# A change to a kernel

A Trainium2 kernel in Tile. Each change is traced through the code before it is run; then its result is given, and at the end why.

## The inputs

From the reference program:

~~~python
D_MODEL = 1024
BATCH = 1
SEQ = 256
DEPTH = 2
GRID_W = 64
CTX_LEN = 256
EPS = 1e-6
MLSTM_HEADS = 8
MLSTM_DQK = 64
MLSTM_DV = 64
MLSTM_CONV = 3
MLSTM_CHUNK = 64
DIFF_HEADS = 4
DIFF_DQK = 64
DIFF_DV = 128
ROPE_BASE = 10000.0
Q_BLOCK = 128
CONV_WIDTH = 31
D_FF = 2816
N_EXPERTS = 8
TOP_K = 2
D_FF_EXPERT = 2816
MOE_BLOCK = 128
MQK = MLSTM_HEADS * MLSTM_DQK
MV = MLSTM_HEADS * MLSTM_DV
MG = 4 * MLSTM_HEADS
DQK = DIFF_HEADS * 2 * DIFF_DQK
DVW = DIFF_HEADS * DIFF_DV
OFF_MQ = 0
OFF_MK = OFF_MQ + MQK
OFF_MV = OFF_MK + MQK
OFF_MO = OFF_MV + MV
OFF_MG = OFF_MO + MV
OFF_DQ = OFF_MG + MG
OFF_DK = OFF_DQ + DQK
OFF_DV = OFF_DK + DQK
IN0_WIDTH = OFF_DV + DVW
MIX0_WIDTH = MV + DVW
kernel_name = 'hybrid_mlstm_diffattn_conformer_moe_dit'
F32 = jnp.float32
~~~

The reference program's inputs, by name, type and shape:

~~~text
x: float32 [1, 256, 1024]
c: float32 [1, 1024]
ctx: float32 [1, 256, 1024]
c_ctx: float32 [1024]
l0_mod_w: float32 [1024, 6144]
l0_mod_b: float32 [6144]
l0_mix_pre_g: float32 [1024]
l0_mix_post_g: float32 [1024]
l0_w_in: float32 [1024, 3616]
l0_mlstm_gate_b: float32 [32]
l0_mlstm_conv_w: float32 [3, 1024]
l0_mlstm_norm_g: float32 [512]
l0_lambda_q1: float32 [64]
l0_lambda_k1: float32 [64]
l0_lambda_q2: float32 [64]
l0_lambda_k2: float32 [64]
l0_diff_norm_g: float32 [512]
l0_w_out: float32 [1024, 1024]
l0_ffn_pre_g: float32 [1024]
l0_ffn_post_g: float32 [1024]
l0_ffn_w1: float32 [1024, 2816]
l0_ffn_w3: float32 [1024, 2816]
l0_ffn_w2: float32 [2816, 1024]
l1_mod_w: float32 [1024, 6144]
l1_mod_b: float32 [6144]
l1_mix_pre_g: float32 [1024]
l1_mix_post_g: float32 [1024]
l1_conv_pw1_w: float32 [1024, 2048]
l1_conv_pw1_b: float32 [2048]
l1_conv_dw_w: float32 [31, 1024]
l1_conv_dw_b: float32 [1024]
l1_conv_ln_g: float32 [1024]
l1_conv_ln_b: float32 [1024]
l1_conv_pw2_w: float32 [1024, 1024]
l1_conv_pw2_b: float32 [1024]
l1_ffn_pre_g: float32 [1024]
l1_ffn_post_g: float32 [1024]
l1_router_w: float32 [1024, 8]
l1_moe_w1: float32 [8, 1024, 2816]
l1_moe_w3: float32 [8, 1024, 2816]
l1_moe_w2: float32 [8, 2816, 1024]
~~~

## The kernel

This version passes the check below. Parts that the changes do not touch are left out, as marked.

~~~python
import math
from contextlib import ExitStack
import numpy as np
import concourse.bass as bass
import concourse.tile as tile
from concourse import mybir
from concourse._compat import with_exitstack
F32 = mybir.dt.float32
F32R = mybir.dt.float32r
I32 = mybir.dt.int32
U32 = mybir.dt.uint32
AF = mybir.ActivationFunctionType
ALU = mybir.AluOpType
AX = mybir.AxisListType
P = 128
D = 1024
KT = D // P
T = 256
TT = T // P
S = 512
DFF = 2816
NE = 8
EPS = 1e-6
NEG = -1.0e30
LAM_INIT = 0.8 - 0.6 * math.exp(-0.3 * 0)
UW = 2048
NPE = 2
def _const_layout():
    names = [
        ("ident", 128),
        ("tri", 128),
        ("iota", 128),
        ("bsel", 96),
        ("div", 1),
        ("iota8", 8),
        ("cos", 256),
        ("sin", 256),
        ("mask", 512),
    ]
    off, o = {}, 0
    for n, w in names:
        off[n] = (o, w)
        o += w
    return off, o
CST, CST_W = _const_layout()
CST_A = CST["cos"][0]
CST_B = CST["mask"][0]
def _constants():
    c = np.zeros((P, CST_W), np.float32)
    def put(n, a):
        o, w = CST[n]
        c[: a.shape[0], o : o + w] = a
    p = np.arange(P)
    put("ident", np.eye(P, dtype=np.float32))
    mf = np.where(p[:, None] <= p[None, :], 0.0, NEG).astype(np.float32)
    mb = np.where(p[:, None] >= p[None, :], 0.0, NEG).astype(np.float32)
    put("mask", np.concatenate([mf, mf, mb, mb], 1))
    f32 = np.float32
    inv = (f32(10000.0) ** (-np.arange(0, 32, 2, dtype=f32) / f32(32))).astype(f32)
    t = np.arange(T)
    row, col = (t // 64).astype(f32), (t % 64).astype(f32)
    d = p % 64
    ang = np.where(
        (d < 32)[:, None], row[None, :] * inv[d % 16][:, None], col[None, :] * inv[d % 16][:, None]
    ).astype(f32)
    put("cos", np.cos(ang).astype(f32))
    put("sin", np.where((p % 32 < 16)[:, None], -np.sin(ang), np.sin(ang)).astype(f32))
    put("tri", (p[:, None] < p[None, :]).astype(np.float32))
    put("iota", np.broadcast_to(p[None, :].astype(np.float32), (P, P)))
    b = np.zeros((P, 8, 12), np.float32)
    for k in range(4):
        b[:64, k, 2 * k] = 1.0
        b[64:, k, 2 * k + 1] = 1.0
        b[:, 4 + k, 8 + k] = 1.0
    put("bsel", b.reshape(P, 96))
    dv = np.zeros((P, 1), np.float32)
    dv[:8], dv[8:12] = 1.0 / 64, 1.0 / 128
    put("div", dv)
    put("iota8", np.broadcast_to(np.arange(8, dtype=np.float32)[None, :], (P, 8)))
    return c
def _col_layout():
# ... lines 82 to 93 left out
COL, COL_W = _col_layout()
def _columns(i):
    c = np.zeros((P, COL_W), np.float32)
    def put(n, a):
        o, w = COL[n]
        c[: a.shape[0], o : o + w] = a
    def v(a):
        a = np.asarray(a).reshape(-1)
        return a.reshape(-1, P).T
    put("c", np.concatenate([v(i["c"]), v(i["c_ctx"])], 1))
    put("modb0", v(i["l0_mod_b"]))
    put("modb1", v(i["l1_mod_b"]))
    for n, k in (
        ("g00", "l0_mix_pre_g"), ("p00", "l0_mix_post_g"), ("g01", "l0_ffn_pre_g"), ("p01", "l0_ffn_post_g"),
# ... lines 108 to 110 left out
    ):
        put(n, v(i[k]))
    w = np.asarray(i["l0_mlstm_conv_w"])
    put("convw", np.stack([v(w[j]) for j in range(3)], 2).reshape(P, 24))
    w = np.asarray(i["l1_conv_dw_w"])
    put("dww", np.stack([v(w[j]) for j in range(31)], 2).reshape(P, 248))
    gb = np.zeros((P, 1), np.float32)
    b = np.asarray(i["l0_mlstm_gate_b"])
    for q in range(4):
        gb[32 * q : 32 * q + 8, 0] = b[8 * q : 8 * q + 8]
    put("gb", gb)
    put("lam", np.stack([np.asarray(i["l0_lambda_" + n]) for n in ("q1", "k1", "q2", "k2")], 1))
    r = np.asarray(i["l1_router_w"])
    put("rw", r.reshape(KT, P, NE).transpose(1, 0, 2).reshape(P, 64))
    return c
def _weights(i):
    us = []
    idx = {}
    def add(key, a):
        idx[key] = len(us)
        us.append(np.asarray(a).reshape(P, -1))
    def wst(w, c0):
        return w[:, c0 : c0 + 256].reshape(KT, P, 2, P).transpose(1, 2, 0, 3)
    def wst8(w, c0):
        return w[:, c0 : c0 + 256].reshape(KT, P, 256).transpose(1, 0, 2)
    def tst(w, k0, c0, n=512):
        nk = UW // n
        return w[k0 * P : (k0 + nk) * P, c0 : c0 + n].reshape(nk, P, n).transpose(1, 0, 2)
# ... lines 139 to 178 left out
def _unit_index():
    z = np.zeros((), np.float32)
    def s(*sh):
        return np.broadcast_to(z, sh)
    i = {
        "l0_mod_w": s(D, 6 * D), "l1_mod_w": s(D, 6 * D), "l0_w_in": s(D, 3616), "l0_w_out": s(D, D),
        "l0_ffn_w1": s(D, DFF), "l0_ffn_w3": s(D, DFF), "l0_ffn_w2": s(DFF, D),
        "l1_conv_pw1_w": s(D, 2 * D), "l1_conv_pw2_w": s(D, D),
        "l1_moe_w1": s(NE, D, DFF), "l1_moe_w3": s(NE, D, DFF), "l1_moe_w2": s(NE, DFF, D),
    }
    return _weights_index(i)
def _weights_index(i):
    us, idx = _weights(i)
    return idx, len(us)
@with_exitstack
def build(ctx: ExitStack, tc: tile.TileContext, d, unit, dbg=None):
    nc = tc.nc
    dbg = dbg or (lambda *a: None)
    sb = ctx.enter_context(tc.tile_pool(name="sb", bufs=1))
    ps = ctx.enter_context(tc.tile_pool(name="ps", bufs=4, space=bass.MemoryType.PSUM))
    ctr = [0]
    def nm(s):
        ctr[0] += 1
        return f"{s}_{ctr[0]}"
    pools = {}
    L0 = {"U8": 3, "W8": 7, "MR": 1, "jk": 1, "eT": 1, "ssm": 1, "cT": 1, "NMh": 1, "NMl": 1, "cst2": 1, "maskr": 1}
    L1 = {"raw2": 2, "whi2": 2, "wlo2": 2, "B8": 7, "oh": 1, "oht": 2}
    RING = {"raw": 4, "whi": 4, "wlo": 4}
    pos_ = {"raw": 0, "whi": 0, "wlo": 0}
    def tl(shape, tag, dt=F32, bufs=1):
        pool = sb
        for n, tags in (("l0", L0), ("l1", L1)):
            if tag in tags:
                pool, bufs = pools[n], tags[tag]
        return pool.tile(shape, dt, tag=tag, name=nm(tag), bufs=RING.get(tag, bufs))
    HW_ = UW // 2
    def ring(tag, dt=F32, w=UW):
        n2 = L1[tag + "2"] if "l1" in pools else 0
        q = pos_[tag] % (RING[tag] + n2)
        pos_[tag] += 1
        return tl([P, w], tag if q < RING[tag] else tag + "2", dt)
    def open_pool(n):
        pools[n] = tc.tile_pool(name=n, bufs=1)
        guard = pools[n]
        pools[n] = guard.__enter__()
        return guard
    def pm(tag="mm"):
        return ps.tile([P, 512], F32, tag=tag, name=nm(tag))
    V, A, G, PE = nc.vector, nc.scalar, nc.gpsimd, nc.tensor
    def mm(out, lhsT, rhs, start, stop):
        PE.matmul(out, lhsT, rhs, start=start, stop=stop)
    def f(ap):
        return ap.bitcast(F32)
    guard = open_pool("l0")
    xt = tl([P, TT, D], "x")
    cxt = tl([P, TT, D], "W8")
    cst = tl([P, CST_A], "cst")
    cst2 = tl([P, CST_B - CST_A], "cst2")
    col = tl([P, COL_W], "col")
    mask0 = tl([P, 512], "cv", bufs=2)
    nc.sync.dma_start(col, d["cols"])
    nc.sync.dma_start(cst, d["cst"][:, :CST_A])
    nc.sync.dma_start(xt, d["x"].rearrange("(t p) d -> p t d", p=P))
    def late_loads():
        nc.sync.dma_start(cst2, d["cst"][:, CST_A:CST_B])
        nc.sync.dma_start(mask0, d["cst"][:, CST_B:])
    def K(n, a=0, b=None):
        o, w = CST[n]
        src, o = (cst, o) if o < CST_A else (cst2, o - CST_A)
        return src[:, o + a : o + (w if b is None else b)]
    def C(n, a=0, b=None):
        o, w = COL[n]
        return col[:, o + a : o + (w if b is None else b)]
    ident = K("ident")
    one = tl([P, P], "one")
    V.memset(one, 1.0)
    mhalf = tl([P, 8], "mhalf")
    V.memset(mhalf, -0.5)
# ... lines 257 to 259 left out
    def raw(key):
        t = ring("raw")
        nc.sync.dma_start(t, d["w"][unit[key]])
        return t
    def split(key):
        return halves(raw(key))
    def halves(r):
        out = []
        for q in range(2):
            rq = r[:, HW_ * q : HW_ * q + HW_]
            hi = ring("whi", F32R, HW_)
            lo = ring("wlo", F32R, HW_)
            A.copy(hi, rq)
            V.tensor_tensor(lo, rq, f(hi), ALU.subtract)
            out.append((hi, lo))
        return out
    def by_k(half, n):
        return [t.rearrange("p (k c) -> p k c", k=n) for t in half]
    def hilo(src, hi, lo):
        A.copy(hi, src)
        V.tensor_tensor(lo, src, f(hi), ALU.subtract)
    sc = tl([P, 16], "sc")
    sct = tl([P, 16], "sct")
# ... lines 283 to 285 left out
    scb = tl([P, KT, 32], "scb")
    V.tensor_copy(scb[:, :, 0:16], sc[:, 0:8].unsqueeze(2).to_broadcast([P, KT, 16]))
    V.tensor_copy(scb[:, :, 16:32], sc[:, 8:16].unsqueeze(2).to_broadcast([P, KT, 16]))
    modc = [tl([P, 48], "modc0"), tl([P, 48], "modc1")]
    modx = tl([P, 16], "modx")
    def mod_finish(l, g, pr):
        rt = tl([P, 512], "cv", bufs=2)
        A.copy(rt, pr)
        pt = pm("aux")
        for b in range(4):
            PE.transpose(pt[:, P * b : P * b + P], rt[:, P * b : P * b + P], ident)
        v = pt.rearrange("p (b c i) -> p b c i", b=4, c=4)
        w = slice(16 * g, 16 * g + 16)
        mb = C("modb%d" % l)[:, w].rearrange("p (c b) -> p b c", b=4)
        V.tensor_tensor(modc[l][:, w].rearrange("p (c b) -> p b c", b=4), v[:, :, :, 0], mb, ALU.add)
        if l == 0 and g == 0:
            V.tensor_tensor(modx.rearrange("p (c b) -> p b c", b=4), v[:, :, :, 16], mb, ALU.add)
    def mod_steps(l, g):
        pr = pm("mm")
        for k in range(KT):
            r = raw(("mod", l, g, k))
            for c in range(4):
                mm(pr[32 * c : 32 * c + 32, :], scb[:, k, :], r[:, 512 * c : 512 * c + 512], k == 0, k == KT - 1)
            if k < KT - 1:
                yield
        mod_finish(l, g, pr)
        yield
    def mod_steps_v(l, g):
        acc = [tl([P, UW // 2], "pT", bufs=2) for _ in range(2)]
        for k in range(KT):
            r = raw(("mod", l, g, k))
            for h in range(2):
                rh = r[:, HW_ * h : HW_ * h + HW_]
                if k == 0:
                    V.tensor_scalar(acc[h], rh, sc[:, k : k + 1], None, ALU.mult)
                else:
                    V.scalar_tensor_tensor(acc[h], rh, sc[:, k : k + 1], acc[h], ALU.mult, ALU.add)
            if k < KT - 1:
                yield
        pr = pm("aux")
        for c in range(4):
            mm(pr[32 * c : 32 * c + 32, :], one[:, :32], acc[c // 2][:, 512 * (c % 2) : 512 * (c % 2) + 512], True, True)
        mod_finish(l, g, pr)
        yield
    background = []
    def fill(n=1000):
        while background and n > 0:
            if next(background[0], 0) == 0:
                background.pop(0)
            else:
                n -= 1
    def gain(g, scale):
        t = tl([P, 8], nm("gain"))
        V.scalar_tensor_tensor(t, scale, 1.0, g, ALU.add, ALU.mult)
        return t
    def rowb(colv, tag="gp"):
        t = tl([P, D], tag)
        for h in range(2):
            p_ = pm("aux")
            for k in range(4):
                PE.transpose(p_[:, P * k : P * k + P], colv[:, 4 * h + k : 4 * h + k + 1].to_broadcast([P, P]), ident)
            A.copy(t[:, 512 * h : 512 * h + 512], p_)
        return t
    def split_k(t):
        return [t[:, k, :] for k in range(t.shape[1])]
    def rstd_tok(ss, n, width):
        m = tl([P, n], nm("ms"))
        V.tensor_scalar(m, ss, 1.0 / width, EPS, ALU.mult, ALU.add)
        r = tl([P, n], nm("rs"))
        G.tensor_tensor(r, m, mhalf[:, :n], ALU.pow)
        return r
    def diag_rstd(src, t):
        ss = tl([P, 3], nm("ss"))
        for c in range(2):
            jk = tl([P, 512], "cvt", mybir.dt.bfloat16, bufs=2)
            A.activation(jk, src[:, t, 512 * c : 512 * c + 512], AF.Square, accum_out=ss[:, c : c + 1])
        V.tensor_tensor(ss[:, 2:3], ss[:, 0:1], ss[:, 1:2], ALU.add)
        r = rstd_tok(ss[:, 2:3], 1, D)
        dg = tl([P, P], "dg", bufs=2)
        V.tensor_scalar(dg, ident, r, None, ALU.mult)
        return dg
    def turn_norm(src, evac):
        dg = [diag_rstd(src, t) for t in range(TT)]
        for kp in range(KT // 2):
            pt = pm("aux")
            for j in range(2):
                for t in range(TT):
                    kk = P * (2 * kp + j)
                    mm(pt[:, T * j + P * t : T * j + P * t + P], src[:, t, kk : kk + P], dg[t], True, True)
            evac(kp, pt)
    def affine(kp, src, gcol, scol, hi2, lo2, keep=None):
        v = tl([P, 2, T], "cv", bufs=2) if keep is None else keep[:, 2 * kp : 2 * kp + 2, :]
        for j in range(2):
            k = 2 * kp + j
            A.activation(v[:, j], src[:, j], AF.Identity, bias=scol[:, k : k + 1], scale=gcol[:, k : k + 1])
        V.tensor_copy(hi2, v)
        V.tensor_tensor(lo2, v, f(hi2), ALU.subtract)
    def prenorm(src, gcol, scol, hi, lo, keep=None):
        def evac(kp, pt):
            k2 = slice(2 * kp, 2 * kp + 2)
            affine(kp, pt.rearrange("p (j t) -> p j t", j=2), gcol, scol, hi[:, k2], lo[:, k2], keep)
        turn_norm(src, evac)
    def postnorm(ys, gp):
        for t in range(TT):
            ss = tl([P, 3], nm("ss"))
            w = tl([P, D], "xn", bufs=2)
            for c in range(2):
                cs = slice(512 * c, 512 * c + 512)
                jk = tl([P, 512], "cvt", mybir.dt.bfloat16, bufs=2)
                A.activation(jk, ys[t][c], AF.Square, accum_out=ss[:, c : c + 1])
                V.tensor_tensor(w[:, cs], ys[t][c], gp[:, cs], ALU.mult)
            V.tensor_tensor(ss[:, 2:3], ss[:, 0:1], ss[:, 1:2], ALU.add)
            r = rstd_tok(ss[:, 2:3], 1, D)
            for c in range(2):
                cs = slice(512 * c, 512 * c + 512)
                V.scalar_tensor_tensor(xt[:, t, cs], w[:, cs], r, xt[:, t, cs], ALU.mult, ALU.add)
    xT = [tl([P, KT, T], "W8") for _ in range(2)]
    def keep_x(z):
        return lambda kp, pt: V.tensor_copy(xT[z][:, 2 * kp : 2 * kp + 2, :], pt.rearrange("p (j t) -> p j t", j=2))
    turn_norm(xt, keep_x(0))
    background.append(mod_steps(0, 0))
    fill()
    nc.sync.dma_start(cxt, d["ctx"].rearrange("(t p) d -> p t d", p=P))
    turn_norm(cxt, keep_x(1))
    late_loads()
    m0 = modc[0]
    uh2 = [tl([P, 4, S], "U8", F32R) for _ in range(2)]
    ul2 = [tl([P, 4, S], t, F32R) for t in ("U8", "W8")]
    uh = [uh2[k // 4][:, k % 4, :] for k in range(KT)]
    ul = [ul2[k // 4][:, k % 4, :] for k in range(KT)]
    for z in range(2):
        m_ = (m0, modx)[z]
        gc = gain(C("g00"), m_[:, 8:16])
        for kp in range(KT // 2):
            k2, tz = slice(2 * kp % 4, 2 * kp % 4 + 2), slice(T * z, T * z + T)
            affine(kp, xT[z][:, 2 * kp : 2 * kp + 2, :], gc, m_[:, 0:8], uh2[kp // 2][:, k2, tz], ul2[kp // 2][:, k2, tz])
    identr = tl([P, P], "identr", F32R)
    A.copy(identr, ident)
    maskr = tl([P, 512], "maskr", F32R)
    A.copy(maskr, mask0)
    def wstat(half, out, n0, n1):
        h, l = by_k(half, KT)
        for k in range(KT):
            mm(out, h[:, k], uh[k][:, n0:n1], k == 0, False)
            mm(out, h[:, k], ul[k][:, n0:n1], False, False)
            mm(out, l[:, k], uh[k][:, n0:n1], False, k == KT - 1)
    qq = tl([P, 2, 4, T], "W8")
    qT, dqT = qq[:, 0], qq[:, 1]
    for j2 in range(2):
        W = split(("q", j2))
        pq = pm()
        for j in range(2):
            wstat(W[j], pq[:, T * j : T * j + T], 0, T)
        for j in range(2):
            i = 2 * j2 + j
            src = pq[:, T * j : T * j + T]
            w = C("convw", 3 * i, 3 * i + 3)
            qc = tl([P, S], "cv", bufs=2)[:, :T]
            V.tensor_scalar(qc, src, w[:, 1:2], None, ALU.mult)
            V.scalar_tensor_tensor(qc[:, 1:], src[:, : T - 1], w[:, 0:1], qc[:, 1:], ALU.mult, ALU.add)
            V.scalar_tensor_tensor(qc[:, : T - 1], src[:, 1:], w[:, 2:3], qc[:, : T - 1], ALU.mult, ALU.add)
            th = tl([P, S], "cvt", bufs=2)[:, :T]
            A.activation(th, qc, AF.Tanh, scale=0.5)
            V.tensor_scalar(th, th, 1.0, 1.0 / 16, ALU.add, ALU.mult)
            V.tensor_tensor(qT[:, i, :], th, qc, ALU.mult)
    wg = tl([P, KT, 32], "v32", bufs=2)
    nc.sync.dma_start(wg, d["wg"])
# ... lines 453 to 459 left out
    for k in range(KT):
        A.copy(ghv[:, k], wgv[:, k])
        V.tensor_tensor(glv[:, k], wgv[:, k], f(gh).rearrange("p k (q h) -> p k q h", q=4)[:, k, :, 0:8], ALU.subtract)
    pg = pm("mm")
    for k in range(KT):
# ... lines 465 to 467 left out
    IG = tl([8, 2, S], "pT", bufs=2)
    LF = tl([8, 2, S], "pT", bufs=2)
# ... lines 470 to 474 left out
    V.scalar_tensor_tensor(r8a, LF, -1.0, LF, ALU.mult, ALU.max)
    A.activation(r8a, r8a, AF.Exp, scale=-1.0)
    A.activation(r8a, r8a, AF.Ln, bias=onec[:8])
    V.scalar_tensor_tensor(LF, LF, 0.0, r8a, ALU.min, ALU.subtract)
    def rev(ap):
        return bass.AP(tensor=ap.tensor, offset=ap.offset + ap.shape[1] - 1, ap=[list(ap.ap[0]), [-1, ap.shape[1]]])
    BC = r8b
    o8 = one[:8, 0:1].to_broadcast([8, T])
    for dr in range(2):
        for z in range(2):
            src, dst = LF[:, dr, T * z : T * z + T], BC[:, dr, T * z : T * z + T]
            if dr == 1:
                src, dst = rev(src), rev(dst)
            V.tensor_tensor_scan(dst, o8, src, 0.0, ALU.mult, ALU.add)
    CS = r8a
    V.tensor_tensor(CS, IG, BC, ALU.subtract)
    bl = [BC[:, 0, S - 1 : S], BC[:, 1, T : T + 1]]
    mi = tl([8, 2], "mi")
    for dr in range(2):
        V.tensor_scalar(CS[:, dr, T:], CS[:, dr, T:], bl[dr], None, ALU.add)
        V.tensor_reduce(mi[:, dr : dr + 1], CS[:, dr, T:], AX.X, ALU.max)
        V.tensor_tensor(mi[:, dr : dr + 1], mi[:, dr : dr + 1], bl[dr], ALU.max)
    MR = tl([8, 2, T], "MR")
    for dr in range(2):
        src, dst = CS[:, dr, 0:T], MR[:, dr, :]
        if dr == 1:
            src, dst = rev(src), rev(dst)
        V.tensor_tensor_scan(dst, o8, src, mi[:, dr : dr + 1], ALU.mult, ALU.max)
    EM = tl([8, 2, T], "cv", bufs=2)
    V.tensor_tensor(EM, BC[:, :, 0:T], MR, ALU.add)
    A.activation(EM, EM, AF.Exp, scale=-1.0)
    NMh = tl([8, 2, T], "NMh", F32R)
    NMl = tl([8, 2, T], "NMl", F32R)
    V.tensor_scalar(MR, MR, -1.0, None, ALU.mult)
    hilo(MR, NMh, NMl)
    pc = pm("aux")
    for dr in range(2):
        for kt in range(4):
            j = dr * 4 + kt
            PE.transpose(pc[:, 8 * j : 8 * j + 8], CS[:, dr, P * kt : P * kt + P], ident[:8, :8])
    for t in range(TT):
        for dr in range(2):
            j = 8 + 2 * t + dr
            PE.transpose(pc[:, 8 * j : 8 * j + 8], EM[:, dr, P * t : P * t + P], ident[:8, :8])
    cT = tl([P, 8, 8], "cT")
    V.tensor_copy(cT, pc[:, 0:64])
    eT = tl([P, TT, 2, 8], "eT")
    V.tensor_copy(eT, pc[:, 64:96])
    dbg("CS", CS)
    dbg("EM", EM)
    kTm = tl([P, 4, S], "W8")
    for j2 in range(2):
        W = split(("k", j2))
        for j in range(2):
# ... lines 529 to 531 left out
            w = C("convw", 12 + 3 * i, 15 + 3 * i)
            kc = tl([P, S], "cv", bufs=2)
            A.mul(kc, pk, w[:, 1:2])
            sv, kv = pk.rearrange("p (z t) -> p z t", z=2), kc.rearrange("p (z t) -> p z t", z=2)
            V.scalar_tensor_tensor(kv[:, :, 1:], sv[:, :, : T - 1], w[:, 0:1], kv[:, :, 1:], ALU.mult, ALU.add)
            V.scalar_tensor_tensor(kv[:, :, : T - 1], sv[:, :, 1:], w[:, 2:3], kv[:, :, : T - 1], ALU.mult, ALU.add)
            th = tl([P, S], "cvt", bufs=2)
            A.activation(th, kc, AF.Tanh, scale=0.5)
            V.tensor_scalar(th, th, 1.0, 0.5, ALU.add, ALU.mult)
            V.tensor_tensor(kTm[:, i, :], th, kc, ALU.mult)
    dbg("kTm", kTm)
    def tstat4(key, evac):
        pv = [pm("mm") for _ in range(4)]
        for j in range(2):
            W = split((key, j))
            fill(1)
            for q in range(2):
              h, l = by_k(W[q], 2)
              for t in range(4):
                ts_ = slice(P * t, P * t + P)
                for k in range(2):
                    kk = 4 * j + 2 * q + k
                    mm(pv[t], uh[kk][:, ts_], h[:, k], kk == 0, False)
                    mm(pv[t], uh[kk][:, ts_], l[:, k], False, False)
                    mm(pv[t], ul[kk][:, ts_], h[:, k], False, kk == KT - 1)
        for t in range(4):
            evac(t, pv[t])
    background += [mod_steps_v(0, 1), mod_steps_v(0, 2)]
    va = tl([P, 4, 8, 66], "W8")
    V.memset(va[:, :, :, 64:66], 1.0)
    tstat4("v", lambda t, p_: A.copy(va[:, t, :, 0:64], p_.rearrange("p (h e) -> p h e", h=8)))
    dkT = tl([P, 4, S], "W8")
    def rope(src, dst):
        a = tl([P, T], "cvt", bufs=2)
        b = tl([P, T], "cvt", bufs=2)
        V.tensor_tensor(a, src, K("cos"), ALU.mult)
        V.stream_shuffle(b, src, [(i + 16) % 32 for i in range(32)])
        V.tensor_tensor(b, b, K("sin"), ALU.mult)
        V.tensor_tensor(dst, a, b, ALU.add)
    for j2 in range(2):
        W = split(("dq", j2))
        pq = pm()
        for j in range(2):
            wstat(W[j], pq[:, T * j : T * j + T], 0, T)
        fill(1)
        qs = tl([P, S], "cv", bufs=2)
        A.copy(qs, pq)
        for j in range(2):
            i = 2 * j2 + j
            rope(qs[:, T * j : T * j + T], dqT[:, i, :])
    for j2 in range(2):
        W = split(("dk", j2))
        for j in range(2):
# ... lines 585 to 587 left out
            fill(1)
            ks = tl([P, S], "cv", bufs=2)[:, :T]
            A.copy(ks, pk[:, :T])
            A.copy(dkT[:, i, T:], pk[:, T:])
            rope(ks, dkT[:, i, :T])
    dv = tl([P, 4, 512], "W8")
    tstat4("dv", lambda t, p_: A.copy(dv[:, t, :], p_))
    sgo = tl([P, 4, T], "xn", bufs=2)
    for j2 in range(2):
        W = split(("o", j2))
        po = pm()
        for j in range(2):
            wstat(W[j], po[:, T * j : T * j + T], 0, T)
            fill(1)
        o = sgo[:, 2 * j2 : 2 * j2 + 2, :]
        A.activation(o, po.rearrange("p (j t) -> p j t", j=2), AF.Tanh, scale=0.5)
        V.tensor_scalar(o, o, 1.0, 0.5, ALU.add, ALU.mult)
        for j in range(2):
            i = 2 * j2 + j
            V.tensor_scalar(sgo[:, i, :], sgo[:, i, :], C("mng", i, i + 1), None, ALU.mult)
    dbg("dkT", dkT)
    dbg("va", va)
    nxt = (slice(P, T), slice(0, P))
    hm = tl([P, TT, 8, 64], "xn", bufs=2)
    mh = tl([P, KT, T], "W8", F32R)
    ml = tl([P, KT, T], "W8", F32R)
    ssm = tl([P, TT, 8], "ssm")
    Ds = {}
    def decay(h):
        selh = identr[:8, h : h + 1].to_broadcast([8, P])
        pa = pm("aux")
        mm(pa, selh, NMh, True, False)
        mm(pa, selh, NMl, False, True)
        pb = pm("aux")
        mm(pb, selh, NMh, True, False)
        mm(pb, selh, NMl, False, False)
        mm(pb, identr, maskr, False, True)
        dt_ = Ds[h] = tl([P, 4, 2, T], "U8")
        pa, pb = (q.rearrange("p (r t) -> p r t", r=2) for q in (pa, pb))
        def ex(dst, src, dr, kt):
            A.activation(dst, src, AF.Exp, bias=cT[:, dr * 4 + kt, h : h + 1])
        for kt in range(2):
            own = slice(P * kt, P * kt + P)
            for dr in range(2):
                ex(dt_[:, kt, dr, own], pb[:, dr, own], dr, kt)
            ex(dt_[:, kt, kt, nxt[kt]], pa[:, kt, nxt[kt]], kt, kt)
        for kt in range(2, 4):
            for dr in range(2):
                ex(dt_[:, kt, dr, :], pa[:, dr, :], dr, kt)
    def scores(h):
        dt_ = Ds[h]
        i, hp_ = h // 2, slice(64 * (h % 2), 64 * (h % 2) + 64)
        for z in range(2):
            pS = pm("mm")
            for kt in range(2):
                ks = P * (2 * z + kt)
                mm(pS[:, T * kt : T * kt + T], kTm[hp_, i, ks : ks + P], qT[hp_, i, :], True, True)
            sv = pS.rearrange("p (k t) -> p k t", k=2)
            if z == 1:
                o = dt_[:, 2:4]
                V.tensor_tensor(o, sv.unsqueeze(2).to_broadcast([P, 2, 2, T]), o, ALU.mult)
                continue
            for kt in range(2):
                own = slice(P * kt, P * kt + P)
                o = dt_[:, kt, kt, :]
                V.tensor_tensor(o, sv[:, kt, :], o, ALU.mult)
                o = dt_[:, kt, 1 - kt, own]
                V.tensor_tensor(o, sv[:, kt, own], o, ALU.mult)
    def values(h):
        dt_ = Ds.pop(h)
        pn = pm("mm")[:, :260].rearrange("p (t r e) -> p t r e", t=TT, r=2)
        for t in range(TT):
            for dr in range(2):
                ks = [2, 3, t] + ([1 - t] if dr == 1 - t else [])
                for n, kt in enumerate(ks):
                    mm(pn[:, t, dr, :], dt_[:, kt, dr, P * t : P * t + P], va[:, kt, h, 0:65], n == 0, n == len(ks) - 1)
        dn = tl([P, TT, 2], "dn", bufs=2)
        V.tensor_scalar(dn, pn[:, :, :, 64], -1.0, None, ALU.mult)
        V.tensor_tensor(dn, dn, pn[:, :, :, 64], ALU.max)
        V.tensor_tensor(dn, dn, eT[:, :, :, h], ALU.max)
        V.reciprocal(dn, dn)
        q = tl([P, TT, 2, 64], "v32", bufs=2)
        V.tensor_tensor(q, pn[:, :, :, 0:64], dn.unsqueeze(3).to_broadcast([P, TT, 2, 64]), ALU.mult)
        V.tensor_tensor(hm[:, :, h, :], q[:, :, 0], q[:, :, 1], ALU.add)
        for t in range(TT):
            jk = tl([P, P], "jk", mybir.dt.bfloat16)
            A.activation(jk[:, :64], hm[:, t, h, :], AF.Square, accum_out=ssm[:, t, h : h + 1])
    def head_norm_t(src, r):
        c = src.shape[2]
        w = tl([P, TT, P], "v32", bufs=2)
        V.tensor_tensor(w.rearrange("p t (c e) -> p t c e", c=c), src, r.unsqueeze(3).to_broadcast([P, TT, c, P // c]), ALU.mult)
        pt = pm("aux")
        for t in range(TT):
            PE.transpose(pt[:, P * t : P * t + P], w[:, t, :], ident)
        return pt[:, :T]
    def pair_rstd(i):
        m = tl([P, TT, 2], nm("pm"))
        V.tensor_scalar(m, ssm[:, :, 2 * i : 2 * i + 2], 1.0 / 64, EPS, ALU.mult, ALU.add)
        r = tl([P, TT, 2], nm("pr"))
        G.tensor_tensor(r, m, mhalf[:, 0:4].rearrange("p (t c) -> p t c", t=TT), ALU.pow)
        return r
    def pair_out(i, r):
        pt = head_norm_t(hm[:, :, 2 * i : 2 * i + 2, :], r)
        v = tl([P, T], "v32", bufs=2)
        V.tensor_tensor(v, pt, sgo[:, i, :], ALU.mult)
        hilo(v, mh[:, i, :], ml[:, i, :])
    lamt = tl([P, 2], "lamt")
    lv = C("lam").rearrange("p (a b) -> p a b", b=2)
    V.tensor_tensor(lamt, lv[:, :, 0], lv[:, :, 1], ALU.mult)
    pl = pm("aux")
    mm(pl[:, 0:2], one, lamt, True, True)
    A.activation(lamt, pl[:, 0:2], AF.Exp)
    nlam = tl([P, 1], "nlam")
    V.tensor_scalar(nlam, lamt[:, 1:2], lamt[:, 0:1], -LAM_INIT, ALU.subtract, ALU.add)
    dng8 = tl([P, 4], "dng8")
    V.tensor_scalar(dng8, C("dng"), 1.0 - LAM_INIT, None, ALU.mult)
    pTs, ess, dif = {}, {}, {}
    def diff_a(h, t):
        mx = tl([P, 2], "mx", bufs=2)
        su = tl([P, 2], "su", bufs=2)
        pS = [pm("mm") for _ in range(2)]
        es = []
        for s in range(2):
            sp = slice(64 * s, 64 * s + 64)
            mm(pS[s], dqT[sp, h, P * t : P * t + P], dkT[sp, h, :], True, True)
        for s in range(2):
            V.tensor_reduce(mx[:, s : s + 1], pS[s], AX.X, ALU.max)
        V.tensor_scalar(mx, mx, -0.125, None, ALU.mult)
        for s in range(2):
            e = tl([P, S], ("cv", "cvt")[s], bufs=2)
            A.activation(e, pS[s], AF.Exp, bias=mx[:, s : s + 1], scale=0.125, accum_out=su[:, s : s + 1])
            es.append(e)
        V.reciprocal(su, su)
        V.tensor_tensor(su[:, 1:2], su[:, 1:2], nlam, ALU.mult)
        V.tensor_scalar(es[1], es[1], su[:, 1:2], None, ALU.mult)
        V.scalar_tensor_tensor(es[0], es[0], su[:, 0:1], es[1], ALU.mult, ALU.add)
        ess[h, t] = es[0]
    def diff_b(h, t):
        e = ess.pop((h, t))
        if t == 0:
            pTs[h] = tl([P, 4, T], "pT", bufs=2)
        pt = pm("aux")
        for kt in range(4):
            PE.transpose(pt[:, P * kt : P * kt + P], e[:, P * kt : P * kt + P], ident)
        A.copy(pTs[h][:, :, P * t : P * t + P], pt.rearrange("p (k t) -> p k t", k=4))
    def diff_v(h):
        pT = pTs.pop(h)
        po = pm("mm")[:, :T].rearrange("p (t c e) -> p t c e", t=TT, c=1)
        for t in range(TT):
            for kt in range(4):
                mm(po[:, t, 0], pT[:, kt, P * t : P * t + P], dv[:, kt, P * h : P * h + P], kt == 0, kt == 3)
        ss = tl([P, TT, 1], nm("dss"))
        for t in range(TT):
            jk = tl([P, P], "jk", mybir.dt.bfloat16)
            A.activation(jk, po[:, t, 0], AF.Square, accum_out=ss[:, t])
        r = tl([P, TT, 1], nm("dr"))
        V.tensor_scalar(ss, ss, 1.0 / P, EPS, ALU.mult, ALU.add)
        G.tensor_tensor(r, ss, mhalf[:, 0:2].unsqueeze(2), ALU.pow)
        dif[h] = po, r
    def diff_out(h):
        pt = head_norm_t(*dif.pop(h))
        g = dng8[:, h : h + 1]
        A.mul(mh[:, 4 + h, :], pt, g)
        V.scalar_tensor_tensor(ml[:, 4 + h, :], pt, g, f(mh)[:, 4 + h, :], ALU.mult, ALU.subtract)
    fill()
    decay(0)
    diff_a(0, 0)
    decay(1)
    scores(0)
    diff_a(0, 1)
    diff_b(0, 0)
    rs_ = {}
    for h in range(8):
        if h < 7:
            scores(h + 1)
        n = h + 2
        if n < 8:
            diff_a(n // 2, n % 2)
        if h + 2 < 8:
            decay(h + 2)
        if n - 1 < 8:
            diff_b((n - 1) // 2, (n - 1) % 2)
        if h % 2 == 1 and h // 2 - 1 in rs_:
            pair_out(h // 2 - 1, rs_.pop(h // 2 - 1))
        values(h)
        if h % 2 == 0 and h < 7:
            diff_v(h // 2)
        else:
            rs_[h // 2] = pair_rstd(h // 2)
            diff_out(h // 2)
    pair_out(3, rs_.pop(3))
    dbg("mh", mh)
    def tstat2(keys, hT, lT, extra=None):
        ys = [[None, None], [None, None]]
        for c in range(2):
            for t in range(TT):
                ys[t][c] = pm("aux")
        for c in range(2):
            for j in range(2):
                W = split(keys + (c, j))
                for q, t in [(q, t) for q in range(2) for t in range(TT)] if 2 * c + j < 3 else [(q, t) for t in range(TT) for q in range(2)]:
                    h, l = by_k(W[q], 2)
                    ts_ = slice(P * t, P * t + P)
                    if j == 0 and q == 0 and extra is not None:
                        extra(ys[t][c], c)
# ... lines 793 to 798 left out
    def gprow(m, a, pcol):
        t = tl([P, 8], nm("gpc"))
        V.tensor_tensor(t, m[:, a : a + 8], pcol, ALU.mult)
        return rowb(t)
    gp = gprow(m0, 16, C("p00"))
    ys = tstat2(("wout",), mh, ml)
    guard.__exit__(None, None, None)
    guard = open_pool("l1")
    postnorm(ys, gp)
    dbg("x0", xt)
    uh = tl([P, KT, T], "B8", F32R)
    ul = tl([P, KT, T], "B8", F32R)
# ... lines 811 to 813 left out
    uh, ul = split_k(uh), split_k(ul)
    gp = gprow(m0, 40, C("p01"))
    ys = [[pm("aux") for _ in range(2)] for _ in range(TT)]
    def ffn_a(jj):
        pp = []
        for n in ("f1", "f3"):
            W = split((n, jj))
            p_ = pm("mm")
            for j in range(2):
                wstat(W[j], p_[:, T * j : T * j + T], 0, T)
            pp.append(p_)
        s = tl([P, 512], "cv", bufs=2)
        A.activation(s, pp[0], AF.Silu)
        V.tensor_tensor(s, s, pp[1], ALU.mult)
        hhl = tl([P, 2, 2, T], "pT", F32R, bufs=2)
        hilo(s.rearrange("p (j t) -> p j t", j=2), hhl[:, 0], hhl[:, 1])
        return hhl
    def ffn_b(jj, hhl):
        hh, hl = hhl[:, 0], hhl[:, 1]
        W = split(("f2", jj))
        for k, t in [(k, t) for k in range(2) for t in range(TT)] if jj < 10 else [(k, t) for t in range(TT) for k in range(2)]:
            h, l = W[k]
            ts_ = slice(P * t, P * t + P)
            for c in range(2):
                cs = slice(512 * c, 512 * c + 512)
                a, z = jj == 0 and k == 0, jj == 10 and k == 1
                mm(ys[t][c], hh[:, k, ts_], h[:, cs], a, False)
                mm(ys[t][c], hh[:, k, ts_], l[:, cs], False, False)
                mm(ys[t][c], hl[:, k, ts_], h[:, cs], False, z)
    prev = None
    for jj in range(11):
# ... lines 845 to 848 left out
    ffn_b(10, prev)
    postnorm(ys, gp)
    dbg("x1", xt)
    m1 = modc[1]
    uh = tl([P, KT, T], "B8", F32R)
# ... lines 854 to 864 left out
    for jj in range(4):
        pp = []
        for n in (jj, 4 + jj):
            W = split(("pw1", n))
# ... lines 869 to 878 left out
    def conv_v(k):
        w = C("dww", 31 * k, 31 * k + 31)
        o = cvo[:, k, :]
        V.tensor_scalar(o, hp[k][:, 0:T], w[:, 0:1], C("dwb", k, k + 1), ALU.mult, ALU.add)
        for q in range(1, 31):
            V.scalar_tensor_tensor(o, hp[k][:, q : q + T], w[:, q : q + 1], o, ALU.mult, ALU.add)
    def conv_pe(k):
        w = C("dww", 31 * k, 31 * k + 31)
        pk = pm("mm")
        for q in range(31):
            dg = tl([P, P], "dg", bufs=2)
            A.mul(dg, ident, w[:, q : q + 1])
            mm(pk[:, :T], dg, hp[k][:, q : q + T], q == 0, q == 30)
        A.activation(cvo[:, k, :], pk[:, :T], AF.Identity, bias=C("dwb", k, k + 1))
# ... lines 893 to 899 left out
    gp = gprow(m1, 16, C("p10"))
# ... lines 901 to 928 left out
    def addb(acc, c):
        for k in range(4):
            j = 4 * c + k
            mm(acc[:, P * k : P * k + P], C("pw2b", j, j + 1).to_broadcast([P, P]), ident, k == 0, False)
# ... lines 933 to 939 left out
    gp = gprow(m1, 40, C("p11"))
# ... lines 941 to 955 left out
    sel = tl([P, TT, NE], "sel")
# ... lines 957 to 989 left out
    V.tensor_copy(cmi, cmax)
    def onehot(dst, iota_eq, selc):
        V.tensor_scalar(dst, K("iota"), iota_eq, selc, ALU.is_equal, ALU.mult)
    def gather(Os, hdst, ldst, w_):
        for k in range(KT // 2):
            for src, dst, eng in ((tkh, hdst, A.copy), (tkl, ldst, V.tensor_copy)):
                p_ = pm("aux")
                for j in range(2):
                    for t in range(TT):
                        kk = 2 * k + j
                        mm(p_[:, w_ * j : w_ * j + w_], src[:, t, P * kk : P * kk + P], Os[t], t == 0, t == TT - 1)
                eng(dst[:, 2 * k : 2 * k + 2, :w_], p_[:, : 2 * w_].rearrange("p (j s) -> p j s", j=2))
    class Expert:
        def __init__(self, load, gTh, gTl, ss_, OTe, gcol, first):
            self.load, self.gTh, self.gTl, self.ss_ = load, gTh, gTl, ss_
            self.OTe, self.gcol, self.first = OTe, gcol, first
            self.s, self.hhl, self.yp = {}, {}, None
        def up(self, j):
            w_ = 512 if j < 5 else 256
            pp = [pm("mm") for _ in range(2)]
            for h in range(2 if j < 5 else 1):
                for n in range(2):
                    W = self.load(("m1", "m3")[n], j, h)
# ... lines 1013 to 1025 left out
        def turn(self, j):
            nf = 4 if j < 5 else 2
            s = self.s.pop(j)
            pt = pm("aux")
            for q in range(nf):
                PE.transpose(pt[:, P * q : P * q + P], s[:, P * q : P * q + P], ident)
            hhl = tl([P, 2, 4, P], "pT", F32R, bufs=2)
            hilo(pt[:, : nf * P].rearrange("p (k s) -> p k s", k=nf), hhl[:, 0, :nf], hhl[:, 1, :nf])
            self.hhl[j] = hhl
        def down(self, j):
# ... lines 1036 to 1039 left out
            for h in range(2 if j < 5 else 1):
                W = self.load("m2", j, h)
# ... lines 1042 to 1071 left out
    def pair(e):
        O = tl([P, TT, 2, P], "oh", F32R)
# ... lines 1074 to 1079 left out
        pt = pm("aux")
# ... lines 1081 to 1084 left out
        OT = tl([P, 2, T], "oht", F32R)
# ... lines 1086 to 1094 left out
    ex = pair(0)
# ... lines 1096 to 1126 left out
            def load(n, j, h):
                r = ring("raw")
                u = unit[(n, 0, j, h)]
                nc.sync.dma_start(r, d["w"][bass.ds(e * nu + u, 1)].rearrange("o p c -> p (o c)"))
                return halves(r)
# ... lines 1132 to 1141 left out
_INDEX = None
# ... lines 1143 to 1157 left out
def kernel(**inputs):
    import concourse.bacc as bacc
    from concourse.bass_utils import run_bass_kernel_spmd
    arrays, idx = arrays_of(inputs)
    nc = bacc.Bacc("TRN2", target_bir_lowering=False, num_devices=1)
    d = {k: nc.dram_tensor(k, a.shape, mybir.dt.from_np(a.dtype), kind="ExternalInput").ap() for k, a in arrays.items()}
    d["out"] = nc.dram_tensor("out", (T, D), F32, kind="ExternalOutput").ap()
    with tile.TileContext(nc) as tc:
        build(tc, d, idx)
    r = run_bass_kernel_spmd(nc, [arrays], core_ids=[0])
    return r.results[0]["out"].reshape(1, T, D)
~~~

## The check

Each version is built for the chip and then run in the instruction-level simulator with its race detector on. The run must end, and the outputs must be finite and agree with the reference within bounds. A version can fail by a data race, a semaphore race, a deadlock, NaN or inf, wrong values, a read of memory that it has not written, or a refusal by the build. The simulator fills memory that was never written with NaN and refuses most reads of bytes that still belong to an earlier tile. Tile gives a tile its slot at its first write; tiles of one tag take their slots in the order in which the code first writes them, while other ready work may be reordered; a deadlock over slots is found when the kernel is built. The race detector takes semaphore waits and drains, with what follows from them, as order. Queue order serves between TensorE's matmuls and transposes, except in the row-tile case below; on another engine it does not order a compute instruction's write after an earlier compute instruction's read, whatever the distance. It also counts as data races, when nothing orders them, two engines on one PSUM bank and 32-partition quadrant, reads included; two matmuls from different row tiles of one tiling mode into one bank and quadrant; and two Pool instructions in which different Q7 cores both read or both write the same 16 partitions, the cores being counted from each operand's start partition. A wait on an engine's compute instruction covers its earlier compute instructions. Most reads of SBUF or PSUM bytes last written under another tensor's name are refused, padding included.

## Change 1, to the kernel above

~~~diff
--- before.py
+++ after.py
@@ -35,7 +35,7 @@
         ("iota8", 8),
         ("cos", 256),
         ("sin", 256),
-        ("mask", 512),
+        ("mask", 384),
     ]
     off, o = {}, 0
     for n, w in names:
@@ -54,7 +54,7 @@
     put("ident", np.eye(P, dtype=np.float32))
     mf = np.where(p[:, None] <= p[None, :], 0.0, NEG).astype(np.float32)
     mb = np.where(p[:, None] >= p[None, :], 0.0, NEG).astype(np.float32)
-    put("mask", np.concatenate([mf, mf, mb, mb], 1))
+    put("mask", np.concatenate([mf, np.zeros_like(mf), mb], 1))
     f32 = np.float32
     inv = (f32(10000.0) ** (-np.arange(0, 32, 2, dtype=f32) / f32(32))).astype(f32)
     t = np.arange(T)
@@ -201,7 +201,7 @@
         ctr[0] += 1
         return f"{s}_{ctr[0]}"
     pools = {}
-    L0 = {"U8": 3, "W8": 7, "MR": 1, "jk": 1, "eT": 1, "ssm": 1, "cT": 1, "NMh": 1, "NMl": 1, "cst2": 1, "maskr": 1}
+    L0 = {"U8": 3, "W8": 7, "jk": 1, "eT": 1, "ssm": 1, "cT": 1, "NMh": 1, "NMl": 1, "WIh": 1, "WIl": 1, "cst2": 1, "maskr": 1}
     L1 = {"raw2": 2, "whi2": 2, "wlo2": 2, "B8": 7, "oh": 1, "oht": 2}
     RING = {"raw": 4, "whi": 4, "wlo": 4}
     pos_ = {"raw": 0, "whi": 0, "wlo": 0}
@@ -235,7 +235,7 @@
     cst = tl([P, CST_A], "cst")
     cst2 = tl([P, CST_B - CST_A], "cst2")
     col = tl([P, COL_W], "col")
-    mask0 = tl([P, 512], "cv", bufs=2)
+    mask0 = tl([P, 3 * P], "cv", bufs=2)
     nc.sync.dma_start(col, d["cols"])
     nc.sync.dma_start(cst, d["cst"][:, :CST_A])
     nc.sync.dma_start(xt, d["x"].rearrange("(t p) d -> p t d", p=P))
@@ -421,7 +421,7 @@
             affine(kp, xT[z][:, 2 * kp : 2 * kp + 2, :], gc, m_[:, 0:8], uh2[kp // 2][:, k2, tz], ul2[kp // 2][:, k2, tz])
     identr = tl([P, P], "identr", F32R)
     A.copy(identr, ident)
-    maskr = tl([P, 512], "maskr", F32R)
+    maskr = tl([P, 3 * P], "maskr", F32R)
     A.copy(maskr, mask0)
     def wstat(half, out, n0, n1):
         h, l = by_k(half, KT)
@@ -494,7 +494,10 @@
         V.tensor_scalar(CS[:, dr, T:], CS[:, dr, T:], bl[dr], None, ALU.add)
         V.tensor_reduce(mi[:, dr : dr + 1], CS[:, dr, T:], AX.X, ALU.max)
         V.tensor_tensor(mi[:, dr : dr + 1], mi[:, dr : dr + 1], bl[dr], ALU.max)
-    MR = tl([8, 2, T], "MR")
+    for dr in range(2):
+        V.tensor_scalar(CS[:, dr, T:], CS[:, dr, T:], mi[:, dr : dr + 1], None, ALU.subtract)
+    A.activation(CS[:, :, T:], CS[:, :, T:], AF.Exp)
+    MR = tl([8, 2, T], "cv", bufs=2)
     for dr in range(2):
         src, dst = CS[:, dr, 0:T], MR[:, dr, :]
         if dr == 1:
@@ -507,6 +510,12 @@
     NMl = tl([8, 2, T], "NMl", F32R)
     V.tensor_scalar(MR, MR, -1.0, None, ALU.mult)
     hilo(MR, NMh, NMl)
+    WI = tl([8, 2, T], "cvt", bufs=2)
+    WIh = tl([8, 2, T], "WIh", F32R)
+    WIl = tl([8, 2, T], "WIl", F32R)
+    for dr in range(2):
+        A.activation(WI[:, dr, :], MR[:, dr, :], AF.Exp, bias=mi[:, dr : dr + 1])
+    hilo(WI, WIh, WIl)
     pc = pm("aux")
     for dr in range(2):
         for kt in range(4):
@@ -557,9 +566,32 @@
         for t in range(4):
             evac(t, pv[t])
     background += [mod_steps_v(0, 1), mod_steps_v(0, 2)]
-    va = tl([P, 4, 8, 66], "W8")
-    V.memset(va[:, :, :, 64:66], 1.0)
-    tstat4("v", lambda t, p_: A.copy(va[:, t, :, 0:64], p_.rearrange("p (h e) -> p h e", h=8)))
+    vc_ = tl([P, 24, 66], "W8")
+    va = [vc_[:, 8 * t : 8 * t + 8, :] for t in range(2)]
+    Cs = vc_[:, 16:24, :].rearrange("p (i r) e -> p i r e", i=4)
+    vac = tl([P, 2, 8, 66], "W8")
+    va += [vac[:, t] for t in range(2)]
+    V.memset(vc_[:, 0:16, 64:66], 1.0)
+    V.memset(vac[:, :, :, 64:66], 1.0)
+    tstat4("v", lambda t, p_: A.copy(va[t][:, :, 0:64], p_.rearrange("p (h e) -> p h e", h=8)))
+    def state():
+        Kw = {}
+        for kt in range(2):
+            pt = pm("aux")
+            for i in range(4):
+                PE.transpose(pt[:, P * i : P * i + P], kTm[:, i, T + P * kt : T + P * kt + P], ident)
+            for dr in range(2):
+                w = Kw[kt, dr] = tl([P, 8, 64], ("cv", "cvt")[dr], bufs=2)
+                V.tensor_tensor(w, pt.rearrange("p (h e) -> p h e", h=8), cT[:, 4 * dr + 2 + kt, :].unsqueeze(2).to_broadcast([P, 8, 64]), ALU.mult)
+        for i in range(4):
+            pC = pm("aux")[:, :264].rearrange("p (r h e) -> p r h e", r=2, h=2)
+            for dr in range(2):
+                for kt in range(2):
+                    mm(pC[:, dr], Kw[kt, dr][:, 2 * i : 2 * i + 2, :], va[2 + kt][:, 2 * i : 2 * i + 2, :], kt == 0, kt == 1)
+            for h2 in range(2):
+                pr = slice(64 * h2, 64 * h2 + 64)
+                A.copy(Cs[pr, i], pC[pr, :, h2, :])
+    state()
     dkT = tl([P, 4, S], "W8")
     def rope(src, dst):
         a = tl([P, T], "cvt", bufs=2)
@@ -606,8 +638,16 @@
             i = 2 * j2 + j
             V.tensor_scalar(sgo[:, i, :], sgo[:, i, :], C("mng", i, i + 1), None, ALU.mult)
     dbg("dkT", dkT)
-    dbg("va", va)
-    nxt = (slice(P, T), slice(0, P))
+    BLK = ([(0, 0), (0, 1), (1, 0)], [(0, 1), (1, 0), (1, 1)])
+    qw = tl([P, 4, 2, T], "U8")
+    selp = tl([P, D], "gp", F32R)[:8, :512]
+    A.copy(selp.rearrange("p (h e) -> p h e", h=8), ident[:8, 0:8].unsqueeze(2).to_broadcast([8, 8, 64]))
+    def state_query(i):
+        pw = pm("aux")
+        sel = selp[:, P * i : P * i + P]
+        mm(pw, sel, WIh, True, False)
+        mm(pw, sel, WIl, False, True)
+        V.tensor_tensor(qw[:, i], pw.rearrange("p (r t) -> p r t", r=2), qT[:, i, :].unsqueeze(1).to_broadcast([P, 2, T]), ALU.mult)
     hm = tl([P, TT, 8, 64], "xn", bufs=2)
     mh = tl([P, KT, T], "W8", F32R)
     ml = tl([P, KT, T], "W8", F32R)
@@ -615,52 +655,44 @@
     Ds = {}
     def decay(h):
         selh = identr[:8, h : h + 1].to_broadcast([8, P])
-        pa = pm("aux")
-        mm(pa, selh, NMh, True, False)
-        mm(pa, selh, NMl, False, True)
-        pb = pm("aux")
-        mm(pb, selh, NMh, True, False)
-        mm(pb, selh, NMl, False, False)
-        mm(pb, identr, maskr, False, True)
-        dt_ = Ds[h] = tl([P, 4, 2, T], "U8")
-        pa, pb = (q.rearrange("p (r t) -> p r t", r=2) for q in (pa, pb))
-        def ex(dst, src, dr, kt):
-            A.activation(dst, src, AF.Exp, bias=cT[:, dr * 4 + kt, h : h + 1])
+        if h % 2 == 0:
+            Ds[h // 2] = tl([P, 2, 2, 3, P], "U8")
+        dt_ = Ds[h // 2][:, h % 2]
+        nmh, nml = (q.rearrange("p r t -> p (r t)") for q in (NMh, NMl))
         for kt in range(2):
-            own = slice(P * kt, P * kt + P)
-            for dr in range(2):
-                ex(dt_[:, kt, dr, own], pb[:, dr, own], dr, kt)
-            ex(dt_[:, kt, kt, nxt[kt]], pa[:, kt, nxt[kt]], kt, kt)
-        for kt in range(2, 4):
-            for dr in range(2):
-                ex(dt_[:, kt, dr, :], pa[:, dr, :], dr, kt)
+            pa = pm("aux")[:, : 3 * P]
+            cs = slice(P * kt, P * kt + 3 * P)
+            mm(pa, selh, nmh[:, cs], True, False)
+            mm(pa, selh, nml[:, cs], False, False)
+            mm(pa, identr, maskr, False, True)
+            pa = pa.rearrange("p (b t) -> p b t", b=3)
+            c = 2 - kt
+            A.activation(dt_[:, kt, :c], pa[:, :c], AF.Exp, bias=cT[:, kt, h : h + 1])
+            A.activation(dt_[:, kt, c:], pa[:, c:], AF.Exp, bias=cT[:, 4 + kt, h : h + 1])
     def scores(h):
-        dt_ = Ds[h]
+        dt_ = Ds[h // 2][:, h % 2]
         i, hp_ = h // 2, slice(64 * (h % 2), 64 * (h % 2) + 64)
-        for z in range(2):
-            pS = pm("mm")
-            for kt in range(2):
-                ks = P * (2 * z + kt)
-                mm(pS[:, T * kt : T * kt + T], kTm[hp_, i, ks : ks + P], qT[hp_, i, :], True, True)
-            sv = pS.rearrange("p (k t) -> p k t", k=2)
-            if z == 1:
-                o = dt_[:, 2:4]
-                V.tensor_tensor(o, sv.unsqueeze(2).to_broadcast([P, 2, 2, T]), o, ALU.mult)
-                continue
-            for kt in range(2):
-                own = slice(P * kt, P * kt + P)
-                o = dt_[:, kt, kt, :]
-                V.tensor_tensor(o, sv[:, kt, :], o, ALU.mult)
-                o = dt_[:, kt, 1 - kt, own]
-                V.tensor_tensor(o, sv[:, kt, own], o, ALU.mult)
+        pS = pm("mm")
+        for kt in range(2):
+            ks = P * kt
+            mm(pS[:, T * kt : T * kt + T], kTm[hp_, i, ks : ks + P], qT[hp_, i, :], True, True)
+        sv = pS.rearrange("p (k b t) -> p k b t", k=2, b=2)
+        for kt in range(2):
+            o = dt_[:, kt, kt : kt + 2]
+            V.tensor_tensor(o, sv[:, kt], o, ALU.mult)
+            o = dt_[:, kt, 2 - 2 * kt]
+            V.tensor_tensor(o, sv[:, kt, kt], o, ALU.mult)
     def values(h):
-        dt_ = Ds.pop(h)
+        dt_ = Ds[h // 2][:, h % 2]
+        i, hp_ = h // 2, slice(64 * (h % 2), 64 * (h % 2) + 64)
         pn = pm("mm")[:, :260].rearrange("p (t r e) -> p t r e", t=TT, r=2)
         for t in range(TT):
             for dr in range(2):
-                ks = [2, 3, t] + ([1 - t] if dr == 1 - t else [])
-                for n, kt in enumerate(ks):
-                    mm(pn[:, t, dr, :], dt_[:, kt, dr, P * t : P * t + P], va[:, kt, h, 0:65], n == 0, n == len(ks) - 1)
+                o = pn[:, t, dr, :]
+                mm(o, qw[hp_, i, dr, P * t : P * t + P], Cs[hp_, i, dr, 0:65], True, False)
+                bs = [(kt, BLK[kt].index((dr, t))) for kt in range(2) if (dr, t) in BLK[kt]]
+                for kt, b in bs:
+                    mm(o, dt_[:, kt, b], va[kt][:, h, 0:65], False, (kt, b) == bs[-1])
         dn = tl([P, TT, 2], "dn", bufs=2)
         V.tensor_scalar(dn, pn[:, :, :, 64], -1.0, None, ALU.mult)
         V.tensor_tensor(dn, dn, pn[:, :, :, 64], ALU.max)
@@ -753,6 +785,7 @@
     decay(0)
     diff_a(0, 0)
     decay(1)
+    state_query(0)
     scores(0)
     diff_a(0, 1)
     diff_b(0, 0)
@@ -765,6 +798,8 @@
             diff_a(n // 2, n % 2)
         if h + 2 < 8:
             decay(h + 2)
+        if h < 3:
+            state_query(h + 1)
         if n - 1 < 8:
             diff_b((n - 1) // 2, (n - 1) % 2)
         if h % 2 == 1 and h // 2 - 1 in rs_:
~~~

### Trace

1. Hunks in order.
- Mask constant: 512 to 384 columns, `[mf, 0, mb]`; `mask0` (tag "cv") and `maskr` narrow to `3 * P`.
- L0 tags: "MR" goes, "WIh" and "WIl" arrive; `MR` moves to "cv".
- `CS[:, dr, T:]` becomes exp(CS − mi); `WI` ("cvt") is exp(mi − MR), split into hi/lo.
- `va` splits into `vc_` (W8, with `Cs` in rows 16:24) and `vac` (W8).
- `state()`: "aux" banks, `Kw` in "cv"/"cvt", writes `Cs`.
- `qw` ("U8"), `selp` ("gp"), `state_query`.
- `decay`, `scores`, `values` rewritten on three blocks per kt; `Ds` per head pair.
- `state_query` calls are placed before and in the loop.

2. Mask. `put("mask", ...)` writes 3·128 = 384 columns into a width of 384. `mask0` receives `d["cst"][:, CST_B:]`, now 384 wide, and `A.copy(maskr, mask0)` covers all of it. Shapes agree.

3. Algebra of the gates. The old context factor was exp(CS_s − MR_t). `mi` is final after its `ALU.max` with `bl`, and the new subtract and `AF.Exp` follow it. At the `WI` line MR already holds −MR, because `V.tensor_scalar(MR, MR, -1.0, ...)` precedes, so `bias=mi` gives exp(mi − MR). The product equals the old factor. Both exponents are at most 0, since `mi` is at least the max of `CS[:, dr, T:]` and the scan starts at `mi`, so no overflow arises. EM reads MR before the negation, as before. The scan reads only `CS[:, dr, 0:T]`, which the new lines leave alone.

4. Tag "cv" around MR. MR takes one of two slots, EM the other. The next printed tiles are the `kc` ones; the first needs MR's or EM's release; MR's last readers are `hilo(MR...)` and the `WI` activations, none of which waits on `kc`. EM's readers are the transposes into `pc`. The tags of `r8a` and `r8b` are in left-out lines, so their relation to "cv" and "cvt" cannot be checked. `WI` is written for both dr before `hilo(WI, WIh, WIl)` reads all of it.

5. W8 slots: 7. First writes: cxt and two xT, ul, qq, kTm, vc_ (seven), then vac, dkT, dv, mh, ml: twelve tiles. Could ml lack a slot? Five must be released: cxt, xT0, xT1 end at the affine calls; ul ends after the "o" projection; vac is read only in `state()`, because `values` uses `va[kt]` with kt in 0, 1 and those lie in `vc_`. So 7 + 5 = 12, and the live set at the end is qq, kTm, vc_, dkT, dv, mh, ml. It closes exactly.

6. U8 slots: 3. The three u tiles are dead after the projections. First writes then run: Ds[0] in `decay(0)`, qw in `state_query(0)`, Ds[1] in `decay(2)` at h=0. Ds[2] comes in `decay(4)` at h=2, after `values(1)` at h=1, the last reader of Ds[0]. Ds[3] comes in `decay(6)` at h=4, after `values(3)`. qw holds one slot throughout. No cycle, although `Ds.pop` is gone: the release depends on accessors, not on the dictionary.

7. Space in L0 per partition: MR −2048, WIh and WIl +4096, maskr −512. The W8 maximum falls from 2112 floats to 2048, so 7·256 = −1792. U8 keeps 8192 bytes (qw is 2048 floats; a Ds pair is 1536). The sum is −256 bytes. "gp" stays at 1024 floats.

8. `state()`. Transpose i puts (h2, d) of heads 2i, 2i+1 at columns 128i + 64·h2 + d, which `(h e)` with h=8 reads as head 2i+h2. Weight `cT[:, 4 * dr + 2 + kt, :]` is j = dr·4 + 2 + kt, the context index. `Kw` makes two "cv" and two "cvt" tiles, all held through the i loop; nothing inside the loop asks those tags for a third. `pC` spans 264 fp32, one bank. dr=0 closes its group (kt 0, 1) before dr=1 starts; the Trainium skill, under PSUM, says a start clears the written bits of the bank but not its data, so dr=0 survives. Rows 0:64 keep h2=0 and rows 64:128 keep h2=1; the off-diagonal blocks are dropped. `Cs[pr, i]` is [64, 2, 66], and both halves of all 66 columns are written before the read of 0:65.

9. Ones columns. `vc_[:, 0:16, 64:66]` and all of `vac`'s 64:66 are set, and `tstat4` fills 0:64 for t=0..3. The matmul in `state()` reads all 66 of `vac`: every byte is written under that name. Does memset of `vc_` miss rows 16:24? It does, and step 8's copies fill them.

10. Operands. `Kw[...][:, 2 * i : 2 * i + 2, :]` is a stationary operand of 2·64 contiguous columns, 128 in all; the moving side is 132 columns. `selp` is F32R, written by A.copy over rows 0:8, columns 0:512, and read as [8, 128] slices only. `qw` multiplies one PSUM operand with one SBUF operand on VectorE, which the Trainium skill's one-PSUM-input rule allows.

11. `state_query` timing. i=0 runs before the loop; h=0, 1, 2 give i=1, 2, 3. `values(2)` needs i=1, written at h=0; `values(6)` needs i=3, written at h=2. All come earlier. `sel` has a 1 at row h for the 64 columns of head h, so pw carries WI of the right head.

12. `decay`. kt=0 takes columns 0:384: (0,t0), (0,t1), (1,t0). kt=1 takes 128:512: (0,t1), (1,t0), (1,t1). These match `BLK`. Mask kt=0: own forward mf, free, own backward mb. Mask kt=1: own forward, free (dr 1, earlier t), own backward. `c = 2 - kt` splits dr 0 from dr 1, with biases `cT[:, kt]` and `cT[:, 4 + kt]`. Correct.

13. `scores`. kt=0: blocks 0, 1 take sv[:,0] with t0, t1; block 2 takes sv[:,0,0]. kt=1: blocks 1, 2 take t0, t1; block 0 takes sv[:,1,1]. All six blocks are scaled once.

14. `values`. (0,t0) uses kt 0; (0,t1) and (1,t0) use both; (1,t1) uses kt 1, and `(kt, b) == bs[-1]` ends each group. The first matmul has K=64 at rows 0 or 64 and the next K=128, into one bank. Is that a row-tile race? The check names different row tiles of one tiling mode; within one pn only one 64-row position occurs, and the others are full-array, another mode. For odd h the start row is 64, a pairing with full matmuls that the old `values` lacked. The full tile covers that row tile, so the 64-row and 128-row instructions need the same rows; a residual doubt remains over how the detector treats it.

15. Weighing. Algebra, block indices, slots and writes all come out consistent. The riskiest new access is the W8 allocation of ml, closed by `vac` having no reader after `state()`; next is the K=64 into K=128 accumulation, closed by the single `hp_` per bank. The hidden tags of `r8a`/`r8b` leave some doubt. The forecast is that the version passes.

Verdict before the run: it passes the check (chance of passing: 83 in 100).

### Result

The version passed the check.

## Why change 1 passed

A near version was refused by the build:

~~~text
AssertionError: matmul: the stationary operand (lhsT) lowers to [[128, 8], [1, 2], [0, 64]], which must be a [K, M] pattern with exactly one free dimension (got 3 dims including the partition dim); slice or rearrange lhsT so its free dims merge (the compiler back end: "RHS AP can only have one free dimension")
  line 1199, in kernel: build(tc, d, idx)
  line 786, in build: state_query(0)
  line 646, in state_query: mm(pw, sel, WIh, True, False)
  line 229, in mm: PE.matmul(out, lhsT, rhs, start=start, stop=stop)
~~~

From that version to this one:

~~~diff
--- before.py
+++ after.py
@@ -641,7 +641,9 @@
     BLK = ([(0, 0), (0, 1), (1, 0)], [(0, 1), (1, 0), (1, 1)])
     qw = tl([P, 4, 2, T], "U8")
+    selp = tl([P, D], "gp", F32R)[:8, :512]
+    A.copy(selp.rearrange("p (h e) -> p h e", h=8), ident[:8, 0:8].unsqueeze(2).to_broadcast([8, 8, 64]))
     def state_query(i):
         pw = pm("aux")
-        sel = identr[:8, 2 * i : 2 * i + 2].unsqueeze(2).to_broadcast([8, 2, 64])
+        sel = selp[:, P * i : P * i + P]
         mm(pw, sel, WIh, True, False)
         mm(pw, sel, WIl, False, True)
~~~

The rule that decides the case comes from the message: a matmul's stationary operand must be a [K, M] pattern with exactly one free dimension. The easiest place to break it is `state_query`, where each of two heads must fill 64 output partitions with its own row of `WIh`.

The near version built that selector as a view, `identr[:8, 2 * i : 2 * i + 2].unsqueeze(2).to_broadcast([8, 2, 64])`. It lowered to `[[128, 8], [1, 2], [0, 64]]`. The two free dims cannot merge, because an outer step of 1 does not equal 64 times the inner step of 0. The builder refused it at `mm(pw, sel, WIh, True, False)`.

In the passing version `A.copy(selp.rearrange("p (h e) -> p h e", h=8), ...)` does the repeating instead, on ScalarE, for all eight heads and 512 columns. Then `sel = selp[:, P * i : P * i + P]` is 8 rows of 128 adjacent columns: one free dim. `decay` may keep a broadcast, since `identr[:8, h : h + 1].to_broadcast([8, P])` has a single free dim of step 0. The stationary slices of `Kw` are 2 by 64 with step 64 between the heads, so they merge to 128.

The rest of the rewrite keeps the sums: context weight exp(CS − mi) times exp(mi − MR) is the old factor, and `BLK` names the same six blocks that `decay` fills.

The trace in hindsight. The forecast was right. Step 10 decided the build risk: it found `Kw` to be 128 contiguous columns and `selp` "read as [8, 128] slices only". It did not state the one-free-dimension rule, and step 15 ranked W8 slots as riskiest instead. Steps 3, 12 and 13 carried the values. No step's conclusion is false. Step 5 only misplaces the end of `cxt`: its last printed reads are in `turn_norm(cxt, keep_x(1))`, before the affine calls, which read `xT`; the count of releases stands. Recounted: 12 W8 tiles against 7 slots with 5 releases; −2048 + 4096 − 512 − 1792 = −256 bytes.

Step 14 left a doubt about K=64 beside K=128 in one bank; the pass shows that the detector accepts it here, and settles nothing about the chip. Step 4 rested on left-out lines for the tags of `r8a` and `r8b`; the pass shows they cause no failure in this run.

To carry over. When a change passes a broadcast view as a matmul's stationary operand, write out its steps and counts: a repeat inside a stride leaves two free dims that do not merge, while a lone step-0 dim or a copied-out contiguous slice stays at one.
